# A change to a kernel

A Trainium2 kernel in raw Bass. Each change is traced through the code before it is run; then its result is given, and at the end why.

## The inputs

From the reference program:

~~~python
D_MODEL = 2048
BATCH = 1
SEQ = 256
DEPTH = 1
HEAD_DIM = 128
D_MIX = D_MODEL
N_MIX_HEADS = D_MIX // HEAD_DIM
N_GMLP_GROUPS = N_MIX_HEADS // 4
N_RET_HEADS = (N_MIX_HEADS - N_GMLP_GROUPS) // 2
N_MLA_HEADS = N_MIX_HEADS - N_GMLP_GROUPS - N_RET_HEADS
RET_WIDTH = N_RET_HEADS * HEAD_DIM
MLA_WIDTH = N_MLA_HEADS * HEAD_DIM
GMLP_WIDTH = N_GMLP_GROUPS * HEAD_DIM
Q_LORA_RANK = D_MODEL // 4
KV_LORA_RANK = 512
QK_NOPE_DIM = 128
QK_ROPE_DIM = 64
V_HEAD_DIM = HEAD_DIM
QK_HEAD_DIM = QK_NOPE_DIM + QK_ROPE_DIM
CHUNK = 128
BLOCK_Q = 128
D_FF = ((8 * D_MODEL // 3 + 255) // 256) * 256
ROPE_BASE = 10000.0
EPS = 1e-6
IN_SIZES = [RET_WIDTH, RET_WIDTH, RET_WIDTH, RET_WIDTH,
            Q_LORA_RANK, KV_LORA_RANK, QK_ROPE_DIM,
            GMLP_WIDTH, GMLP_WIDTH]
IN_SPLITS = [int(s) for s in np.cumsum(IN_SIZES)[:-1]]
D_IN = int(sum(IN_SIZES))
kernel_name = "hybrid_retention_mla_gmlp_swiglu"
_drawn_inputs = setup_inputs
def setup_inputs(seed: int = 0) -> dict:
    key = jax.random.key(seed)
    ks = jax.random.split(key, 20)
    f32 = jnp.float32
    def w(k, shape, fan_in):
        return jax.random.normal(k, shape, f32) * (fan_in ** -0.5)
    def gain(k, shape):
        return 1.0 + 0.02 * jax.random.normal(k, shape, f32)
    L = DEPTH
    tri = jnp.tril(jnp.ones((CHUNK, CHUNK), f32))
    w_s = jax.random.normal(ks[10], (L, N_GMLP_GROUPS, CHUNK, CHUNK), f32) * (CHUNK ** -0.5) * tri
    return {
        "x": jax.random.normal(ks[0], (BATCH, SEQ, D_MODEL), f32),
        "positions": jnp.broadcast_to(jnp.arange(SEQ, dtype=jnp.int32), (BATCH, SEQ)),
        "attn_norm": gain(ks[1], (L, D_MODEL)),
        "w_in": w(ks[2], (L, D_MODEL, D_IN), D_MODEL),
        "mla_q_norm": gain(ks[3], (L, Q_LORA_RANK)),
        "w_uq": w(ks[4], (L, Q_LORA_RANK, N_MLA_HEADS * QK_HEAD_DIM), Q_LORA_RANK),
        "mla_kv_norm": gain(ks[5], (L, KV_LORA_RANK)),
        "w_ukv": w(ks[6], (L, KV_LORA_RANK, N_MLA_HEADS * (QK_NOPE_DIM + V_HEAD_DIM)), KV_LORA_RANK),
        "gmlp_v_norm": gain(ks[7], (L, GMLP_WIDTH)),
        "gmlp_w_s": w_s,
        "gmlp_b_s": 1.0 + 0.02 * jax.random.normal(ks[11], (L, N_GMLP_GROUPS, CHUNK), f32),
        "mix_norm": gain(ks[12], (L, D_MIX)),
        "w_out": w(ks[13], (L, D_MIX, D_MODEL), D_MIX),
        "ffn_norm": gain(ks[14], (L, D_MODEL)),
        "w_gate": w(ks[15], (L, D_MODEL, D_FF), D_MODEL),
        "w_up": w(ks[16], (L, D_MODEL, D_FF), D_MODEL),
        "w_down": w(ks[17], (L, D_FF, D_MODEL), D_FF),
        "final_norm": gain(ks[18], (D_MODEL,)),
    }
def setup_inputs(seed=0):
    import zlib
    import numpy as np
    out = dict(_drawn_inputs(seed))
    spreads = {}
    factors = {'mla_q_norm': 6.444,
     'mla_kv_norm': 4.258,
     'gmlp_v_norm': 8.0,
     'gmlp_b_s': 8.0,
     'mix_norm': 4.099,
     'ffn_norm': 4.75,
     'final_norm': 2.828}
    for name, (base, spread) in spreads.items():
        noise = np.random.default_rng([zlib.crc32(name.encode()), seed]).standard_normal(out[name].shape)
        drawn = base * np.exp(spread * noise) if base else spread * noise
        out[name] = __import__('jax').numpy.asarray(drawn.astype(out[name].dtype))
    for name, factor in factors.items():
        out[name] = (out[name] * factor).astype(out[name].dtype)
    return out
~~~

## The kernel

This version passes the check below. Parts that the changes do not touch are left out, as marked.

~~~python
from contextlib import ExitStack
import numpy as np
import concourse.bass as bass
from concourse import mybir
F32 = mybir.dt.float32
F32R = mybir.dt.float32r
I32 = mybir.dt.int32
ACT = mybir.ActivationFunctionType
ALU = mybir.AluOpType
AX = mybir.AxisListType
P = 128
TOK = 2
D = 2048
KT = D // P
COLS = 512
KC = 4
RING = 4
AHEAD = 3
# ... lines 19 to 21 left out
D_FF = 5632
FS = D_FF // COLS
HKT = D_FF // P
# ... lines 25 to 35 left out
FF0 = 66
FB = KT // 2
DN0 = FF0 + FS * FB
N_CHUNKS = DN0 + HKT
SUMS = (0, 2, 4, 5)
NS = len(SUMS)
BY_DMA = 7
DQ = HKT // 2
DSUMS = (0, 4, 7, 10, 13, 16)
DNS = len(DSUMS)
# ... lines 46 to 77 left out
for _step, _pairs in ((58, (0, 1)), (59, (2, 3)), (62, (4,)), (63, (5,)), (FF0, (6, 7))):
    put(_step, *(("xs2" if _pair in SUMS else "xt2", _pair) for _pair in _pairs))
# ... lines 80 to 83 left out
def ring(n):
    return n - sum(FF0 + BY_DMA + FB * i < n for i in range(FS))
def slot_user(n):
    r = ring(n) - RING
    return next(m for m in range(n) if ring(m) == r and not (FF0 <= m < DN0 and (m - FF0) % FB == BY_DMA))
def read_by(engine, n):
    return sum(engine in READERS[u[0]] for u in ORDER[:n + 1])
def build(nc, t):
    with ExitStack() as ctx:
        base = (nc.sbuf_base + 31) // 32 * 32
        def at(name, offset, shape, dt=F32):
            return nc.alloc_sbuf_tensor_at(name, [P, *shape], dt, offset=base + offset)
        def sem(name):
            return ctx.enter_context(nc.semaphore(name))
        K = 1024
        raw = [at(f"raw{i}", 8 * K * i, [KC, COLS]) for i in range(RING)]
        w_lo = [at(f"w_lo{i}", 8 * K * i, [KC, COLS], F32R) for i in range(RING)]
        w_hi = [at(f"w_hi{i}", 32 * K + 8 * K * i, [KC, COLS], F32R) for i in range(RING)]
        t_sum = [at(f"t_sum{i}", 64 * K + 8 * K * i, [4, COLS]) for i in range(2)]
# ... lines 103 to 112 left out
        for p in range(FB):
            blocks = [7, P] if p in SUMS else [2, 2 * P]
            size = 4 * blocks[0] * blocks[1]
            xp_hi.append(at(f"xp_hi{p}", offset, blocks, F32R))
            xp_lo.append(at(f"xp_lo{p}", offset + size, blocks, F32R))
# ... lines 118 to 120 left out
        hid = at("hid", H0, [HKT, 2 * P])
        ti_sum = [at(f"ti_sum{i}", H0 + 8 * K * i, [4, COLS]) for i in range(2)]
        ti_lo = [at(f"ti_lo{i}", H0 + 8 * K * i, [4, COLS], F32R) for i in range(2)]
        ti_hi = [at(f"ti_hi{i}", H0 + 16 * K + 8 * K * i, [4, COLS], F32R) for i in range(2)]
        xi = [at(f"xi{i}", 64 * K + 4 * K * i, [8, P]) for i in range(NI)]
        xi_hi = [at(f"xi_hi{i}", H0 + 51 * K + 512 + 4 * K * i, [4, P], F32R) for i in range(NI)]
        xi_lo = [at(f"xi_lo{i}", H0 + 53 * K + 512 + 4 * K * i, [4, P], F32R) for i in range(NI)]
        mix_in = at("mix_in", 144 * K, [4, COLS])
        mix = at("mix", H0 + 44 * K, [4, COLS])
        gate = at("gate", H0 + 52 * K, [TOK, COLS])
        xf = at("xf", H0 + 56 * K, [8, P])
        xo_hi = [at(f"xo_hi{i}", 112 * K + 8 * K * i, [8, P], F32R) for i in range(RING)]
        xo_lo = [at(f"xo_lo{i}", 116 * K + 8 * K * i, [8, P], F32R) for i in range(RING)]
        sf = at("sf", 144 * K, [4, P])
        yT_hi = at("yT_hi", H0, [KT, 2 * P], F32R)
        yT_lo = at("yT_lo", H0 + 16 * K, [KT, 2 * P], F32R)
        ckT_hi, ckT_lo = at("ckT_hi", H0 + 8 * K, [4, 2 * P], F32R), at("ckT_lo", H0 + 24 * K, [4, 2 * P], F32R)
        cqT_hi, cqT_lo = at("cqT_hi", H0 + 12 * K, [4, 2 * P], F32R), at("cqT_lo", H0 + 28 * K, [4, 2 * P], F32R)
        Z0 = 64 * K
        z_ret = at("z_ret", Z0, [TOK, 3072])
        y_ret, v_mla, z_v, z_g = (z_ret[:, :, 768 * j:768 * (j + 1)] for j in range(4))
        sq_mla = z_v
        wsT = z_ret[:, 0, 2304:2816].rearrange("p (g c) -> p g c", g=GH)
# ... lines 144 to 186 left out
        S = at("stats", SM + 1664, [192])
# ... lines 188 to 209 left out
        ps = ctx.enter_context(nc.psum_tensor("ps", [P, 8, 512], F32))
        bank = [ps[:, i, :] for i in range(8)]
# ... lines 212 to 214 left out
        raw_in = [sem(f"raw_in{i}") for i in range(4)]
# ... lines 216 to 223 left out
        hi_ready, lo_ready = sem("hi_ready"), sem("lo_ready")
        chunk_used = sem("chunk_used")
# ... lines 226 to 236 left out
        sum_step, tops_hi = sem("sum_step"), sem("tops_hi")
# ... lines 238 to 242 left out
        turned, hid_kept = sem("turned"), sem("hid_kept")
        xo_split, xo_step, xo_made = sem("xo_split"), sem("xo_step"), sem("xo_made")
# ... lines 245 to 273 left out
        def _(sp):
            def load(n, slot, src):
                sp.wait_ge(chunk_used, n - (RING - 1))
                k, c = src.shape[1], src.shape[2]
                sp.dma_start(raw[slot][:, 0:k, 0:c], src).then_inc(raw_in[slot], 16)
            def load_rows(n, slot, src):
                sp.wait_ge(chunk_used, n - (RING - 1))
                sp.dma_start(raw[slot][:].rearrange("p a b -> p (a b)").unsqueeze(1), src).then_inc(raw_in[slot], 16)
# ... lines 282 to 289 left out
            sp.dma_start(raw[3][:].rearrange("p a b -> p (a b)").unsqueeze(1), w_i3[:, 3:4, :]).then_inc(raw_in[3], 16)
# ... lines 291 to 320 left out
            def load_ring(n, src):
                sp.wait_ge(chunk_used, slot_user(n) + 1)
                sp.dma_start(raw[ring(n) % 4][:].rearrange("p a b -> p (a b)").unsqueeze(1), src).then_inc(raw_in[ring(n) % 4], 16)
            def load_apart(i):
# ... lines 325 to 328 left out
                else:
                    sp.wait_ge(chunk_used, FF0 + FB * i)
                sp.dma_start(d_raw[:].rearrange("p a b -> p (a b)").unsqueeze(1),
                             w_gu[:, FB * i + BY_DMA:FB * i + BY_DMA + 1, :]).then_inc(d_in, 16)
# ... lines 333 to 351 left out
        def _(pool):
# ... lines 353 to 363 left out
            parts, rest = [], 2.0 * np.pi
# ... lines 365 to 395 left out
        def _(act):
# ... lines 397 to 436 left out
            def in_hi(n):
                slot, s = n % 4, in_sum(n)
                act.wait_ge(raw_in[slot], 16 * (n // 4 + 1))
                blocks = slice(0, 4) if s is None else slice(1, 4)
# ... lines 441 to 479 left out
            for n in range(FB - AHEAD, C0):
# ... lines 481 to 483 left out
                if g and p == 4:
# ... lines 485 to 487 left out
                    nc.scalar.activation(mix_in[:, 0, :], bank[4], ACT.Copy).then_inc(in_mix_first, 1)
                if p < FB - 1:
# ... lines 490 to 496 left out
                    if n in (13, 14):
# ... lines 498 to 501 left out
                        nc.scalar.activation(cols, cols, ACT.Copy, scale=nx.r[:, b:b + 1]).then_inc(z_scaled, 1)
# ... lines 503 to 509 left out
            for n in range(C0, UQ0):
# ... lines 511 to 523 left out
                for u in UNITS.get(n, []):
                    kind, h = u
                    if kind == "rt":
                        nc.scalar.activation(qkT[:].rearrange("p a b -> p (a b)"), unit(u)[:], ACT.Copy).then_inc(unit_act, 1)
                    elif kind == "ro":
                        nc.scalar.activation(y_ret[:, :, h * P:(h + 1) * P],
                                             unit(u)[:, 0:256].rearrange("p (t d) -> p t d", t=TOK),
                                             ACT.Copy).then_inc(unit_act, 1)
# ... lines 532 to 550 left out
            for n in range(UQ0, G0):
                j, h = n - UQ0, 2 * ((n - UQ0) % 3)
                b0 = 2 * (n % 2)
                if n == UQ0:
                    for b in range(2):
                        nc.scalar.activation(pe[:, :, 6 + b, :], z_c[:, :, 2 * COLS:2 * COLS + PE_W], ACT.Copy).then_inc(kpe_put, 1)
# ... lines 557 to 563 left out
                act.wait_ge(chunk_used, n + 1)
                if n < UKV0:
                    nc.scalar.activation(pe[:, :, h:h + 2, :],
                                         bank[b0 + 1][:, 0:256].rearrange("p (t a b) -> p t a b", t=TOK, a=2),
                                         ACT.Copy).then_inc(proj_free, 1)
                else:
                    nc.scalar.activation(v_mla[:, :, h * P:(h + 2) * P],
                                         bank[b0 + 1][:].rearrange("p (t d) -> p t d", t=TOK),
                                         ACT.Copy).then_inc(proj_free, 1)
# ... lines 573 to 577 left out
                for u in UNITS.get(n, []):
# ... lines 579 to 583 left out
                    elif kind == "pt":
                        nc.scalar.activation(peT[:, 2 * j:2 * j + 2, :].rearrange("p a b -> p (a b)"), unit(u)[:],
                                             ACT.Copy).then_inc(unit_act, 1)
# ... lines 587 to 604 left out
            def prep_hi(i, q, parts="bt"):
                r, p = ring(FF0 + FB * i + q), q % FB
                slot = r % 4
                if "b" in parts:
                    act.wait_ge(raw_in[slot], 16 * (r // 4 + 1))
                if p not in SUMS:
                    nc.scalar.activation(w_hi[slot][:], raw[slot][:], ACT.Copy).then_inc(hi_ready, 1)
                    return
                s, done = SUMS.index(p), SUMS.index(p) + NS * (q // FB)
                if "b" in parts:
                    nc.scalar.activation(w_hi[slot][:, 1:4, :], raw[slot][:, 1:4, :], ACT.Copy).then_inc(hi_ready, 1)
                if "t" not in parts:
                    return
                act.wait_ge(sum_step, i * (3 * NS) + 3 * (done + 1))
                nc.scalar.activation(t_hi[s % 2][:], t_sum[s % 2][:], ACT.Copy).then_inc(tops_hi, 1)
            x2_step = {55 + 1: 0, 57: 1, 61: 2, 65: 3}
            for n in range(G0, FF0):
# ... lines 622 to 628 left out
                if n + AHEAD >= FF0:
                    prep_hi(0, n + AHEAD - FF0, "b" if n == FF0 - 1 else "bt")
                elif n != MID:
                    high(n + AHEAD)
                if n in XS_SPLIT:
                    s = XS_SPLIT[n]
                    act.wait_ge(xs_sum, 3 * s + 3)
                    nc.scalar.activation(xp_hi[SUMS[s]][:], xf[:, 1:8, :], ACT.Copy).then_inc(xs_hi, 1)
                for u in UNITS.get(n, []):
                    kind, h = u
                    if kind == "ms":
                        act.wait_ge(masked, h + 1)
                        for b, cols in ((1, slice(0, 256)), (0, slice(256, 384))):
                            nc.scalar.activation(probs[:, cols], probs[:, cols], ACT.Exp, bias=nmax[:, b:b + 1],
                                                 scale=QK ** -0.5, accum_out=psums[:, b:b + 1]).then_inc(exped, 1)
                    elif kind == "ptr":
                        nc.scalar.activation(pT[:], unit(u)[:, 0:384], ACT.Copy).then_inc(unit_act, 1)
                    elif kind == "mo":
                        o = unit(u)
                        act.wait_ge(inverted, h + 1)
                        for b in range(TOK):
                            ins = nc.scalar.activation(y_mla[:, b, h * P:(h + 1) * P], o[:, b * P:(b + 1) * P], ACT.Copy,
                                                       scale=rinv[:, 2 * (h % 3) + b:2 * (h % 3) + b + 1])
                        ins.then_inc(unit_act, 1)
                    elif kind == "yt":
                        split_hi(u, yT_hi, G_MIX)
                    elif kind == "xt2":
                        split_pair_hi(u, unit(u))
                    elif kind == "xs2":
                        fill_sums(u, unit(u))
                if n == MID:
                    high(n + AHEAD)
# ... lines 661 to 670 left out
                    root(ngm, 1, P)
                if n in x2_step:
                    s = x2_step[n]
                    for b in range(TOK):
                        act.wait_ge(acc_free, ACC_O + 2 * s + b + 1)
                        if s + b:
# ... lines 677 to 707 stand in the diff
                                         scale=-1.0).then_inc(negated, 1)
            def ffn(i, first=False, last=False):
                for p in range(FB):
                    if p == 0 and first:
                        for j, u in enumerate(UNITS[FF0]):
                            act.wait_ge(unit_filled, INDEX[u] + 1)
# ... lines 714 to 720 stand in the diff
                            act.wait_ge(mixed, i * 2)
                        nc.scalar.activation(mix[:, 0, :], bank[4], ACT.Copy).then_inc(mix_first, 1)
                    if p == FB - 1:
                        if first:
                            act.wait_ge(nx2.ready, 1)
                        for b in range(TOK):
# ... lines 727 to 740 stand in the diff
            ffn(FS - 1, last=True)
            nc.scalar.activation(nx3.rms[:, 0:1], eps, ACT.Sqrt).then_inc(table_set, 1)
            def square_bank(h, b, up):
                done = 4 * h + 2 * b + up
                if done == 3:
                    act.wait_ge(chunk_used, DN0 + DQ)
                else:
                    act.wait_ge(down_done, done + (1 if h == 0 else 0))
                if done >= 2:
                    act.wait_ge(nx3.squared, done - 1)
                c = 4 * b + 2 * h + up
                nc.scalar.activation(junk_f[:, done % 2, :], bank[2 * up + b], ACT.Square,
                                     accum_out=ss_x3[:, c:c + 1]).then_inc(nx3.squared, 1)
# ... lines 754 to 760 stand in the diff
                    act.wait_ge(mix_done, 2 * (FS + h) + 1)
                    act.wait_ge(mixed, 2 * (FS + h))
                    nc.scalar.activation(mix[:, 0, :], bank[4], ACT.Copy).then_inc(mix_first, 1)
                if m == DQ - 1:
                    for b in range(TOK):
                        for up in range(2):
                            square_bank(0, b, up)
                if m + AHEAD < 2 * DQ:
                    down_hi(m + AHEAD)
            for b in range(TOK):
# ... lines 771 to 780 left out
                nc.scalar.activation(cols, cols, ACT.Copy, scale=nx3.r[:, b:b + 1]).then_inc(scaled_act, 1)
# ... lines 782 to 784 left out
        def _(dve):
# ... lines 786 to 791 left out
            def low(n, k=KC, c=COLS):
                dve.wait_ge(hi_ready, n + 1)
                nc.vector.tensor_tensor(w_lo[n % 4][:, 0:k, 0:c], raw[n % 4][:, 0:k, 0:c],
                                        w_hi[n % 4][:, 0:k, 0:c].bitcast(F32), ALU.subtract).then_inc(lo_ready, 1)
# ... lines 796 to 798 left out
            def split_lo(u, dst, hi, gain):
                b, kt = filled(u), 2 * u[1]
                dve.wait_ge(unit_act, read_by("a", INDEX[u]))
                for k in (kt, kt + 1):
                    ins = nc.vector.scalar_tensor_tensor(
                        out=dst[:, k, :], in0=b[:, (k - kt) * 256:(k - kt + 1) * 256],
                        scalar=gcols[:, gain + k:gain + k + 1], in1=hi[:, k, :].bitcast(F32),
                        op0=ALU.mult, op1=ALU.subtract)
                ins.then_inc(unit_dve, 1)
            def sum_heads(norm, squares_of, heads):
                dve.wait_ge(norm.squared, 1)
                nc.vector.tensor_reduce(norm.ss.rearrange("p (t h) -> p t h", t=TOK),
                                        squares_of.rearrange("p t (h d) -> p t h d", h=heads),
                                        AX.X, ALU.add).then_inc(norm.summed, 1)
# ... lines 813 to 816 left out
            def scale_heads(norm, y, heads):
                v = y.rearrange("p t (h d) -> p t h d", h=heads)
                r = norm.r.rearrange("p (t h) -> p t h", t=TOK).unsqueeze(3).to_broadcast([P, TOK, heads, P])
# ... lines 820 to 822 left out
            def split_x_lo(k):
# ... lines 824 to 827 left out
                if k in IN_SUMS:
                    nc.vector.tensor_tensor(xT_lo[:, 2 * k:2 * k + 2, :].rearrange("p a b -> p (a b)"),
                                            xi[IN_SUMS.index(k)][:, 0:4, :].rearrange("p a b -> p (a b)"),
                                            xT_hi[:, 2 * k:2 * k + 2, :].rearrange("p a b -> p (a b)").bitcast(F32),
                                            ALU.subtract).then_inc(xT_made, 1)
# ... lines 833 to 841 left out
            def x_sums(s):
                a = xi[s]
                dve.wait_ge(xi_filled, s + 1)
                nc.vector.tensor_tensor(a[:, 4:6, :], a[:, 0:4:3, :], a[:, 1:2, :].to_broadcast([P, 2, P]),
                                        ALU.subtract).then_inc(xi_step, 1)
                dve.wait_ge(xi_step, 3 * s + 1)
                nc.vector.tensor_tensor(a[:, 6, :], a[:, 5, :], a[:, 0, :], ALU.add).then_inc(xi_step, 1)
                dve.wait_ge(xi_step, 3 * s + 2)
                nc.vector.tensor_tensor(a[:, 7, :], a[:, 2, :], a[:, 6, :], ALU.subtract).then_inc(xi_step, 1)
            def x_sums_lo(s):
                dve.wait_ge(xi_sums_hi, s + 1)
                nc.vector.tensor_tensor(xi_lo[s][:], xi[s][:, 4:8, :], xi_hi[s][:].bitcast(F32),
                                        ALU.subtract).then_inc(xi_made, 1)
            def in_lo(n):
                slot, s = n % 4, in_sum(n)
                if s is None:
                    dve.wait_ge(hi_ready, n + 1)
                    nc.vector.tensor_tensor(w_lo[slot][:], raw[slot][:], w_hi[slot][:].bitcast(F32),
                                            ALU.subtract).then_inc(lo_ready, 1)
                    return
                t_in, t_in_lo, t_in_hi = ti_sum[s % 2], ti_lo[s % 2], ti_hi[s % 2]
                t1, t3, t2, t4 = (t_in[:, j, :] for j in range(4))
                b12, b22, b21 = raw[slot][:, 0, :], raw[slot][:, 2, :], raw[slot][:, 3, :]
                dve.wait_ge(raw_in[slot], 16 * (n // 4 + 1))
                nc.vector.tensor_tensor(t_in[:, 0:2, :], raw[slot][:, 1:3, :],
                                        b12.unsqueeze(1).to_broadcast([P, 2, COLS]), ALU.add).then_inc(in_sum_step, 1)
                dve.wait_ge(in_sum_step, 3 * s + 1)
                nc.vector.tensor_tensor(t2, t1, b22, ALU.add).then_inc(in_sum_step, 1)
                dve.wait_ge(in_sum_step, 3 * s + 2)
                nc.vector.tensor_tensor(t4, t2, b21, ALU.add).then_inc(in_sum_step, 1)
                dve.wait_ge(in_sum_step, 3 * s + 3)
                dve.wait_ge(hi_ready, n + 1)
# ... lines 874 to 876 left out
                nc.vector.tensor_tensor(t_in_lo[:], t_in[:], t_in_hi[:].bitcast(F32), ALU.subtract).then_inc(lo_ready, 1)
            def in_mix_sums(g):
# ... lines 879 to 881 left out
                nc.vector.tensor_tensor(v, mix_in[:, 0, :], bank[5], ALU.subtract).then_inc(in_mix_step, 1)
                dve.wait_ge(in_mix_step, 3 * g - 2)
                nc.vector.tensor_tensor(u3_u4, ps[:, 6:8, :], v.unsqueeze(1).to_broadcast([P, 2, COLS]),
                                        ALU.add).then_inc(in_mix_step, 1)
                dve.wait_ge(in_mix_step, 3 * g - 1)
                nc.vector.tensor_tensor(v, bank[7], mix_in[:, 1, :], ALU.add).then_inc(in_mix_step, 1)
            def in_mix_banks(g, half):
                if half == 0:
                    dve.wait_ge(in_part_done, g)
                else:
                    dve.wait_ge(chunk_used, FB * g + 6)
                    dve.wait_ge(in_mix_step, 3 * g)
                banks = ps[:, 2 * half:2 * half + 2, :]
                nc.vector.tensor_tensor(banks, banks, mix_in[:, 2 * half:2 * half + 2, :],
                                        ALU.subtract if half else ALU.add).then_inc(in_mixed, 1)
            split_x_lo(0)
            for k, (j, made) in enumerate(zip(FIRST, (first_lo, first_lo, first_lo, lo_ready))):
                if k < 3:
                    dve.wait_ge(first_hi, k + 1)
                else:
                    dve.wait_ge(hi_ready, 1)
                nc.vector.tensor_tensor(w_lo[0][:, j, :], raw[0][:, j, :], w_hi[0][:, j, :].bitcast(F32),
                                        ALU.subtract).then_inc(made, 1)
            for n in (1, 2):
                split_x_lo(n)
                for j, hi, count, made in ((0, half_hi, n, half_lo), (2, hi_ready, n + 1, lo_ready)):
                    dve.wait_ge(hi, count)
                    nc.vector.tensor_tensor(w_lo[n][:, j:j + 2, :], raw[n][:, j:j + 2, :],
                                            w_hi[n][:, j:j + 2, :].bitcast(F32), ALU.subtract).then_inc(made, 1)
# ... lines 911 to 932 left out
            for n in range(C0, UQ0):
# ... lines 934 to 943 left out
                if 0 <= h < RH:
# ... lines 945 to 958 left out
                    nc.vector.tensor_tensor(rot[:], rot[:], rot_t[:], ALU.add).then_inc(rotated, 1)
# ... lines 960 to 969 left out
            for n in range(UQ0, G0):
# ... lines 971 to 977 left out
                if n != UKV0:
                    low(n + AHEAD, c=width(n + AHEAD))
                else:
                    dve.wait_ge(proj_free, 6)
                    dve.wait_ge(kpe_put, 2)
                    for b in range(TOK):
                        for half, other in ((0, 32), (32, 0)):
                            nc.vector.tensor_tensor(pe_t[:, b, :, half:half + 32], pe[:, b, :, other:other + 32],
                                                    sin_m[:, b, half:half + 32].unsqueeze(1).to_broadcast([P, 8, 32]), ALU.mult).then_inc(dve_step, 1)
                            step += 1
                    dve.wait_ge(dve_step, step)
                    for b in range(TOK):
                        ins = nc.vector.tensor_tensor(pe[:, b], pe[:, b], cos_m[:, b, :].unsqueeze(1).to_broadcast([P, 8, PE_W]), ALU.mult)
                    then(ins)
                    nc.vector.tensor_tensor(pe[:], pe[:], pe_t[:], ALU.add).then_inc(pe_rotated, 1)
                    low(n + AHEAD, c=width(n + AHEAD))
                for u in UNITS.get(n, []):
                    if u[0] == "ck":
                        split_lo(u, ckT_lo, ckT_hi, G_KV)
                    elif u[0] == "yt":
                        split_lo(u, yT_lo, yT_hi, G_MIX)
            def split_pair_lo(u, b):
                pair = u[1]
                dve.wait_ge(unit_act, read_by("a", INDEX[u]))
                for j in range(2):
                    k = 2 * pair + j
                    ins = nc.vector.scalar_tensor_tensor(
                        out=xp_lo[pair][:, j, :], in0=b[:, j * 256:(j + 1) * 256],
                        scalar=gcols[:, G_FFN + k:G_FFN + k + 1], in1=xp_hi[pair][:, j, :].bitcast(F32),
                        op0=ALU.mult, op1=ALU.subtract)
                ins.then_inc(unit_dve, 1)
            def add_sums(u):
                s = SUMS.index(u[1])
                dve.wait_ge(unit_act, read_by("a", INDEX[u]))
                a21, a11, a12, a22 = (xf[:, j, :] for j in range(4))
                s1, n2, s3, s4 = (xf[:, j, :] for j in range(4, 8))
                nc.vector.tensor_tensor(s1, a22, a21, ALU.subtract).then_inc(xs_sum, 1)
                nc.vector.tensor_tensor(s3, a11, a21, ALU.subtract)
                dve.wait_ge(xs_sum, 3 * s + 1)
                nc.vector.tensor_tensor(n2, s1, a11, ALU.add).then_inc(xs_sum, 1)
                dve.wait_ge(xs_sum, 3 * s + 2)
                nc.vector.tensor_tensor(s4, a12, n2, ALU.subtract).then_inc(xs_sum, 1)
            def split_sums(s):
# ... lines 1021 to 1027 stand in the diff
                    dve.wait_ge(hi_ready, r + 1)
                    nc.vector.tensor_tensor(w_lo[slot][:], raw[slot][:], w_hi[slot][:].bitcast(F32),
                                            ALU.subtract).then_inc(lo_ready, 1)
                    return
                s, done = SUMS.index(p) % 2, SUMS.index(p) + NS * (q // FB)
                t1, t3, t2, t4 = (t_sum[s][:, j, :] for j in range(4))
                b12, b22, b21 = raw[slot][:, 0, :], raw[slot][:, 2, :], raw[slot][:, 3, :]
                if "s" in parts:
# ... lines 1036 to 1053 stand in the diff
            out_step = {56: 0, 57: 1, 61: 2, 65: 3}
            for n in range(G0, FF0):
                if n in out_step:
                    s = out_step[n]
                    dve.wait_ge(acc_done, DONE_O + s + 1)
                    for b in range(TOK):
                        if b:
                            dve.wait_ge(chunk_used, n + 1)
                        cols = xin[:, b, s * COLS:(s + 1) * COLS]
                        nc.vector.tensor_tensor(cols, bank[2 * (s % 2) + b][:], cols, ALU.add).then_inc(acc_free, 1)
                if n == O0:
# ... lines 1065 to 1071 stand in the diff
                    split_sums(XS_SPLIT[n])
                h = n - MS0 - 1
                if 0 <= h < MH:
                    dve.wait_ge(exped, 2 * h + 2)
                    nc.vector.reciprocal(rinv[:, 2 * (h % 3):2 * (h % 3) + 2], psums).then_inc(inverted, 1)
                for u in UNITS.get(n, []):
                    kind, h = u
                    if kind == "ms":
# ... lines 1080 to 1083 left out
                        ins = nc.vector.tensor_tensor(probs[:, P:3 * P].rearrange("p (a c) -> p a c", a=2),
                                                      b[:, P:3 * P].rearrange("p (a c) -> p a c", a=2),
                                                      causal[:].unsqueeze(1).to_broadcast([P, 2, P]), ALU.add)
# ... lines 1087 to 1091 left out
                    elif kind == "gs":
# ... lines 1093 to 1095 left out
                        for j in range(2):
                            g = 2 * h + j
                            cols = z_gu[:, :, g * P:(g + 1) * P]
                            nc.vector.scalar_tensor_tensor(
                                out=cols, in0=b[:, j * 256:(j + 1) * 256].rearrange("p (t c) -> p t c", t=TOK),
                                scalar=gcols[:, G_BS + g:G_BS + g + 1], in1=cols, op0=ALU.add, op1=ALU.mult).then_inc(gm_sum, 1)
                        dve.wait_ge(gm_sum, 2 * h + 2)
                        dve.sem_inc(unit_dve, 1)
                    elif kind == "yt":
                        split_lo(u, yT_lo, yT_hi, G_MIX)
                    elif kind == "xt2":
                        split_pair_lo(u, filled(u))
                    elif kind == "xs2":
                        add_sums(u)
                if n == MID:
                    low(n + AHEAD)
# ... lines 1112 to 1116 left out
                if n == G0 + 6:
                    dve.wait_ge(vgain_in, 16)
                    nc.vector.tensor_tensor(z_gv[:], z_gv[:], vgain.unsqueeze(1).to_broadcast([P, TOK, COLS]),
# ... lines 1120 to 1127 left out
            def mix_sums(i):
# ... lines 1129 to 1131 left out
                nc.vector.tensor_tensor(v, mix[:, 0, :], bank[5], ALU.subtract).then_inc(mix_step, 1)
                dve.wait_ge(mix_step, i * 3 + 1)
                nc.vector.tensor_tensor(u3_u4, ps[:, 6:8, :], v.unsqueeze(1).to_broadcast([P, 2, COLS]),
                                        ALU.add).then_inc(mix_step, 1)
                dve.wait_ge(mix_step, i * 3 + 2)
                nc.vector.tensor_tensor(v, bank[7], mix[:, 1, :], ALU.add).then_inc(mix_step, 1)
            def mix_banks(i, half, used):
                if half == 0:
                    dve.wait_ge(part_done, i + 1)
                else:
                    dve.wait_ge(chunk_used, used)
                    dve.wait_ge(mix_step, i * 3 + 3)
                banks = ps[:, 2 * half:2 * half + 2, :]
                nc.vector.tensor_tensor(banks, banks, mix[:, 2 * half:2 * half + 2, :],
# ... lines 1146 to 1152 stand in the diff
                if q not in DSUMS:
                    dve.wait_ge(hi_ready, r + 1)
                    nc.vector.tensor_tensor(w_lo[slot][:], raw[slot][:], w_hi[slot][:].bitcast(F32),
                                            ALU.subtract).then_inc(lo_ready, 1)
                    dve.wait_ge(xo_split, m + down_sums_before(m) + 1)
                    nc.vector.tensor_tensor(xo_lo[m % 4][:, 0:4, :], x, xo_hi[m % 4][:, 0:4, :].bitcast(F32),
                                            ALU.subtract).then_inc(xo_made, 1)
                    return
                s = down_sums_before(m)
# ... lines 1162 to 1189 stand in the diff
                dve.wait_ge(xo_split, m + s + 2)
                nc.vector.tensor_tensor(xo_lo[m % 4][:, 4:8, :], sf[:], xo_hi[m % 4][:, 4:8, :].bitcast(F32),
                                        ALU.subtract).then_inc(xo_made, 1)
            def ffn(i, first=False, last=False):
                for p in range(FB):
                    if p == 0 and first:
# ... lines 1196 to 1205 stand in the diff
                            if b == 0:
                                dve.wait_ge(ffn_done, i * 3 + 3)
                            else:
                                dve.wait_ge(chunk_used, i * FB + (FF0 + FB))
# ... lines 1210 to 1224 stand in the diff
                        nc.vector.tensor_reduce(nx2.ss, ss_x2.rearrange("p (t s) -> p t s", t=TOK), AX.X,
                                                ALU.add).then_inc(nx2.summed, 1)
                        invert(nx2)
            ffn(0, first=True)
            for i in range(1, FS - 1):
                ffn(i)
            ffn(FS - 1, last=True)
            def residual(h, half):
                i, col = FS + h, 1024 * h + COLS * half
# ... lines 1234 to 1236 left out
                parts = mix[:, 2 * half:2 * half + 2, :]
                nc.vector.tensor_tensor(parts, parts, xin[:, :, col:col + COLS],
                                        ALU.subtract if half else ALU.add).then_inc(res_step, 1)
                dve.wait_ge(res_step, 2 * h + half + 1)
            def gain_bank(h, b, up):
                col = 1024 * h + COLS * up
                nc.vector.tensor_tensor(xin[:, b, col:col + COLS], bank[2 * up + b], fnorm[:, col:col + COLS],
                                        ALU.mult).then_inc(gained, 1)
            for m in range(2 * DQ):
                h, q = divmod(m, DQ)
                if q == DSUMS[-1]:
                    mix_sums(FS + h)
                    residual(h, 0)
                    mix_banks(FS + h, 0, None)
                    residual(h, 1)
                    mix_banks(FS + h, 1, DN0 + m + 2)
                if m == DQ - 1:
# ... lines 1254 to 1258 left out
                if m + AHEAD < 2 * DQ:
                    down_lo(m + AHEAD)
            for b in range(TOK):
                for up in range(2):
                    dve.wait_ge(nx3.squared, 4 + 2 * b + up + 1)
                    if up:
                        nc.vector.tensor_reduce(nx3.ss[:, b:b + 1], ss_x3[:, 4 * b:4 * b + 4], AX.X,
                                                ALU.add).then_inc(nx3.summed, 1)
# ... lines 1267 to 1274 left out
        def _(pe_):
# ... lines 1276 to 1279 left out
            def rows(n, b, src_hi, src_lo, kts, banks, start, stop, width=COLS, first=0):
                cols = slice(b * P, (b + 1) * P)
# ... lines 1282 to 1286 left out
            def chunk(n, src_hi, src_lo, kts, banks, start, stop, width=COLS, free=None, i=0, body=0, done=None):
                pe_.wait_ge(lo_ready, i * body + (n + 1))
                for b in range(TOK):
# ... lines 1290 to 1292 left out
                    if b == 0 and stop:
                        mm.then_inc(done or acc_done, 1)
                    if b == 0 and n == MID:
                        run_units(n)
                mm.then_inc(chunk_used, 1)
# ... lines 1298 to 1407 left out
            def in_side(n, b, half, kts, start=False, stop=False, resumed=False):
                slot, pair, toks = n % 4, IN_ORDER[n // FB][n % FB], slice(b * P, (b + 1) * P)
                blocks = [2 * j + 1 - half for j in kts]
# ... lines 1411 to 1492 left out
            for n in range(UQ0, G0):
# ... lines 1494 to 1514 left out
                for b in range(TOK):
                    toks = slice(b * P, (b + 1) * P)
                    for k in range(4):
                        parts = [m[:, k, 0:2 * head_w].rearrange("p (h c) -> p h c", h=2)[:, :, off:off + rest] for m in (hi, lo)]
# ... lines 1519 to 1694 left out
            last = range(2 * DQ - 3, 2 * DQ)
# ... lines 1696 to 1752 left out
~~~

## The check

Each version is built for the chip and then run in the instruction-level simulator with its race detector on. The run must end, and the outputs must be finite and agree with the reference within bounds. A version can fail by a data race, a semaphore race, a deadlock, NaN or inf, wrong values, a read of memory that it has not written, or a refusal by the build. The simulator fills memory that was never written with NaN and refuses most reads of bytes that still belong to an earlier tile.

## Change 1, to the kernel above

~~~diff
--- before.py
+++ after.py
@@ -677,31 +677,33 @@
                             act.wait_ge(nx2.squared, 2 * s + b)
                         nc.scalar.activation(sq_g[:, 0, :], xin[:, b, s * COLS:(s + 1) * COLS], ACT.Square,
                                              accum_out=ss_x2[:, b * 4 + s:b * 4 + s + 1]).then_inc(nx2.squared, 1)
-            def keep_hidden(i, banks):
-                for u in range(2):
+            def keep_hidden(i, units=(0, 1)):
+                for u in units:
                     act.wait_ge(turned, i * 2 + (u - 1))
                     nc.scalar.activation(hid[:, bass.ds(i * 4 + (2 * u - 4), 2), :].rearrange("p a b -> p (a b)"),
-                                         bank[banks[u]], ACT.Copy).then_inc(hid_kept, 1)
+                                         bank[3], ACT.Copy).then_inc(hid_kept, 1)
             def down_sums_before(m):
                 return sum(d % DQ in DSUMS for d in range(m))
-            def down_hi(m):
+            def down_hi(m, parts="bt"):
                 r, q = ring(DN0 + m), m % DQ
                 slot = r % 4
-                act.wait_ge(raw_in[slot], 16 * (r // 4 + 1))
-                blocks = slice(1, 4) if q in DSUMS else slice(0, 4)
-                nc.scalar.activation(w_hi[slot][:, blocks, :], raw[slot][:, blocks, :], ACT.Copy).then_inc(hi_ready, 1)
-                act.wait_ge(hid_kept, 2 * FS if q >= DQ - 2 else 2 * FS - 2)
-                nc.scalar.activation(xo_hi[m % 4][:, 0:4, :].rearrange("p a b -> p (a b)"),
-                                     hid[:, 2 * q:2 * q + 2, :].rearrange("p a b -> p (a b)"), ACT.Copy).then_inc(xo_split, 1)
-                if q in DSUMS:
+                if "b" in parts:
+                    act.wait_ge(raw_in[slot], 16 * (r // 4 + 1))
+                    blocks = slice(1, 4) if q in DSUMS else slice(0, 4)
+                    nc.scalar.activation(w_hi[slot][:, blocks, :], raw[slot][:, blocks, :], ACT.Copy).then_inc(hi_ready, 1)
+                    act.wait_ge(hid_kept, 2 * FS if q >= DQ - 2 else 2 * FS - 2)
+                    nc.scalar.activation(xo_hi[m % 4][:, 0:4, :].rearrange("p a b -> p (a b)"),
+                                         hid[:, 2 * q:2 * q + 2, :].rearrange("p a b -> p (a b)"), ACT.Copy).then_inc(xo_split, 1)
+                if "t" in parts and q in DSUMS:
                     s = down_sums_before(m)
                     act.wait_ge(sum_step, 3 * (NS * FS + s + 1))
                     nc.scalar.activation(t_hi[s % 2][:], t_sum[s % 2][:], ACT.Copy).then_inc(tops_hi, 1)
                     act.wait_ge(xo_step, 3 * (s + 1))
                     nc.scalar.activation(xo_hi[m % 4][:, 4:8, :], sf[:], ACT.Copy).then_inc(xo_split, 1)
-            def prep_apart(i):
+            def apart_hi(i):
                 act.wait_ge(d_in, 16 * (i + 1))
                 nc.scalar.activation(d_hi[:], d_raw[:], ACT.Copy).then_inc(d_hi_made, 1)
+            def apart_negated(i):
                 act.wait_ge(d_hi_made, i + 1)
                 for half in (slice(0, 2), slice(2, 4)):
                     nc.scalar.activation(d_lo[:, half, :], d_hi[:, half, :].bitcast(F32), ACT.Copy,
@@ -714,7 +716,7 @@
                             split_pair_hi(u, late_bank[j])
                         prep_hi(i, 2, "t")
                     elif p == 0:
-                        keep_hidden(i, (3, 3))
+                        keep_hidden(i, (0,))
                     if p == SUMS[-1]:
                         act.wait_ge(mix_done, i * 2 + 1)
                         if not first:
@@ -727,14 +729,32 @@
                             act.wait_ge(ffn_done, i * 3 + (b + 1))
                             nc.scalar.activation(gate[:, b, :], bank[b], ACT.Silu,
                                                  scale=nx2.r[:, b:b + 1]).then_inc(gate_set, 1)
-                    if last and p + AHEAD >= FB:
-                        down_hi(p + AHEAD - FB)
-                    elif p + AHEAD != BY_DMA:
-                        prep_hi(i, p + AHEAD)
-                    if p == (3 if first else 2):
-                        prep_apart(i)
+                    q = p + AHEAD
+                    if q == BY_DMA:
+                        if last:
+                            down_hi(0, "b")
+                        else:
+                            prep_hi(i, FB, "b")
+                    elif q == FB:
+                        if last:
+                            down_hi(0, "t")
+                        else:
+                            prep_hi(i, FB, "t")
+                    elif last and q > FB:
+                        down_hi(q - FB)
+                    elif q in SUMS:
+                        prep_hi(i, q, "b")
+                        if p == (2 if first else 1):
+                            apart_negated(i)
+                        prep_hi(i, q, "t")
+                    else:
+                        prep_hi(i, q)
                     if first and p == 0:
                         root(nx2, 1, D)
+                    elif p == 0:
+                        keep_hidden(i, (1,))
+                    if p == (1 if first else 0):
+                        apart_hi(i)
             ffn(0, first=True)
             for i in range(1, FS - 1):
                 ffn(i)
@@ -754,7 +774,7 @@
             for m in range(2 * DQ):
                 h, q = divmod(m, DQ)
                 if m == 0:
-                    keep_hidden(FS, (3, 3))
+                    keep_hidden(FS)
                     act.wait_ge(chunk_used, DN0)
                     act.dma_start(fnorm[:], t["final_norm"].partition_broadcast(P)).then_inc(fnorm_in, 16)
                 if q == DSUMS[-1]:
@@ -1021,7 +1041,7 @@
                 dve.wait_ge(xs_hi, s + 1)
                 nc.vector.tensor_tensor(xp_lo[SUMS[s]][:], xf[:, 1:8, :], xp_hi[SUMS[s]][:].bitcast(F32),
                                         ALU.subtract).then_inc(xs_made, 1)
-            def prep_lo(i, q, parts="sl"):
+            def prep_lo(i, q, parts="swl"):
                 r, p = ring(FF0 + FB * i + q), q % FB
                 slot = r % 4
                 if p not in SUMS:
@@ -1036,18 +1056,22 @@
                     dve.wait_ge(raw_in[slot], 16 * (r // 4 + 1))
                     if p == SUMS[-1]:
                         dve.wait_ge(chunk_used, i * FB + (FF0 + SUMS[1] + 1))
+                    if q == FB:
+                        dve.wait_ge(chunk_used, i * FB + (FF0 + SUMS[2] + 1))
                     nc.vector.tensor_tensor(t_sum[s][:, 0:2, :], raw[slot][:, 1:3, :],
                                             b12.unsqueeze(1).to_broadcast([P, 2, COLS]), ALU.add).then_inc(sum_step, 1)
                     dve.wait_ge(sum_step, i * (3 * NS) + (3 * done + 1))
                     nc.vector.tensor_tensor(t2, t1, b22, ALU.add).then_inc(sum_step, 1)
                     dve.wait_ge(sum_step, i * (3 * NS) + (3 * done + 2))
                     nc.vector.tensor_tensor(t4, t2, b21, ALU.add).then_inc(sum_step, 1)
+                if "w" in parts or "l" in parts:
+                    dve.wait_ge(sum_step, i * (3 * NS) + (3 * done + 3))
+                    dve.wait_ge(hi_ready, r + 1)
+                if "w" in parts:
+                    nc.vector.tensor_tensor(w_lo[slot][:, 1:4, :], raw[slot][:, 1:4, :], w_hi[slot][:, 1:4, :].bitcast(F32),
+                                            ALU.subtract)
                 if "l" not in parts:
                     return
-                dve.wait_ge(sum_step, i * (3 * NS) + (3 * done + 3))
-                dve.wait_ge(hi_ready, r + 1)
-                nc.vector.tensor_tensor(w_lo[slot][:, 1:4, :], raw[slot][:, 1:4, :], w_hi[slot][:, 1:4, :].bitcast(F32),
-                                        ALU.subtract)
                 dve.wait_ge(tops_hi, i * NS + (done + 1))
                 nc.vector.tensor_tensor(t_lo[s][:], t_sum[s][:], t_hi[s][:].bitcast(F32),
                                         ALU.subtract).then_inc(lo_ready, 1)
@@ -1065,7 +1089,7 @@
                     invert(nmla)
                     scale_heads(nmla, y_mla[:], MH).then_inc(mla_ready, 1)
                 if n + AHEAD >= FF0:
-                    prep_lo(0, n + AHEAD - FF0, "s" if n == FF0 - 1 else "sl")
+                    prep_lo(0, n + AHEAD - FF0, "s" if n == FF0 - 1 else "swl")
                 elif n != MID:
                     low(n + AHEAD)
                 if n in XS_SPLIT:
@@ -1146,7 +1170,7 @@
                                         ALU.subtract if half else ALU.add).then_inc(mixed, 1)
             def down_sums_before(m):
                 return sum(d % DQ in DSUMS for d in range(m))
-            def down_lo(m):
+            def down_lo(m, parts="swl"):
                 r, q = ring(DN0 + m), m % DQ
                 slot = r % 4
                 x = hid[:, 2 * q:2 * q + 2, :].rearrange("p a (t c) -> p (a t) c", t=TOK)
@@ -1162,28 +1186,33 @@
                 t1, t3, t2, t4 = (t_sum[s % 2][:, j, :] for j in range(4))
                 b12, b22, b21 = raw[slot][:, 0, :], raw[slot][:, 2, :], raw[slot][:, 3, :]
                 before = 3 * (NS * FS + s)
-                dve.wait_ge(raw_in[slot], 16 * (r // 4 + 1))
-                nc.vector.tensor_tensor(t_sum[s % 2][:, 0:2, :], raw[slot][:, 1:3, :],
-                                        b12.unsqueeze(1).to_broadcast([P, 2, COLS]), ALU.add).then_inc(sum_step, 1)
-                dve.wait_ge(sum_step, before + 1)
-                nc.vector.tensor_tensor(t2, t1, b22, ALU.add).then_inc(sum_step, 1)
-                dve.wait_ge(sum_step, before + 2)
-                nc.vector.tensor_tensor(t4, t2, b21, ALU.add).then_inc(sum_step, 1)
-                s3_s1, n2, s4 = sf[:, 0:2, :], sf[:, 2, :], sf[:, 3, :]
-                dve.wait_ge(xo_split, m + s + 1)
-                if s:
-                    dve.wait_ge(xo_made, DSUMS[(s - 1) % DNS] + DQ * ((s - 1) // DNS) + 1)
-                nc.vector.tensor_tensor(s3_s1, x[:, 0:4:3, :], x[:, 1:2, :].to_broadcast([P, 2, P]),
-                                        ALU.subtract).then_inc(xo_step, 1)
-                dve.wait_ge(xo_step, 3 * s + 1)
-                nc.vector.tensor_tensor(n2, sf[:, 1, :], x[:, 0, :], ALU.add).then_inc(xo_step, 1)
-                dve.wait_ge(xo_step, 3 * s + 2)
-                nc.vector.tensor_tensor(s4, x[:, 2, :], n2, ALU.subtract).then_inc(xo_step, 1)
-                dve.wait_ge(sum_step, before + 3)
-                dve.wait_ge(hi_ready, r + 1)
-                nc.vector.tensor_tensor(w_lo[slot][:, 1:4, :], raw[slot][:, 1:4, :], w_hi[slot][:, 1:4, :].bitcast(F32),
-                                        ALU.subtract)
-                nc.vector.tensor_tensor(xo_lo[m % 4][:, 0:4, :], x, xo_hi[m % 4][:, 0:4, :].bitcast(F32), ALU.subtract)
+                if "s" in parts:
+                    dve.wait_ge(raw_in[slot], 16 * (r // 4 + 1))
+                    nc.vector.tensor_tensor(t_sum[s % 2][:, 0:2, :], raw[slot][:, 1:3, :],
+                                            b12.unsqueeze(1).to_broadcast([P, 2, COLS]), ALU.add).then_inc(sum_step, 1)
+                    dve.wait_ge(sum_step, before + 1)
+                    nc.vector.tensor_tensor(t2, t1, b22, ALU.add).then_inc(sum_step, 1)
+                    dve.wait_ge(sum_step, before + 2)
+                    nc.vector.tensor_tensor(t4, t2, b21, ALU.add).then_inc(sum_step, 1)
+                    s3_s1, n2, s4 = sf[:, 0:2, :], sf[:, 2, :], sf[:, 3, :]
+                    dve.wait_ge(hid_kept, 2 * FS - 2)
+                    if s:
+                        dve.wait_ge(xo_made, DSUMS[(s - 1) % DNS] + DQ * ((s - 1) // DNS) + 1)
+                    nc.vector.tensor_tensor(s3_s1, x[:, 0:4:3, :], x[:, 1:2, :].to_broadcast([P, 2, P]),
+                                            ALU.subtract).then_inc(xo_step, 1)
+                    dve.wait_ge(xo_step, 3 * s + 1)
+                    nc.vector.tensor_tensor(n2, sf[:, 1, :], x[:, 0, :], ALU.add).then_inc(xo_step, 1)
+                    dve.wait_ge(xo_step, 3 * s + 2)
+                    nc.vector.tensor_tensor(s4, x[:, 2, :], n2, ALU.subtract).then_inc(xo_step, 1)
+                if "w" in parts:
+                    dve.wait_ge(sum_step, before + 3)
+                    dve.wait_ge(hi_ready, r + 1)
+                    nc.vector.tensor_tensor(w_lo[slot][:, 1:4, :], raw[slot][:, 1:4, :], w_hi[slot][:, 1:4, :].bitcast(F32),
+                                            ALU.subtract)
+                    dve.wait_ge(xo_split, m + s + 1)
+                    nc.vector.tensor_tensor(xo_lo[m % 4][:, 0:4, :], x, xo_hi[m % 4][:, 0:4, :].bitcast(F32), ALU.subtract)
+                if "l" not in parts:
+                    return
                 dve.wait_ge(tops_hi, NS * FS + s + 1)
                 nc.vector.tensor_tensor(t_lo[s % 2][:], t_sum[s % 2][:], t_hi[s % 2][:].bitcast(F32),
                                         ALU.subtract).then_inc(lo_ready, 1)
@@ -1196,10 +1225,15 @@
                         for j, u in enumerate(UNITS[FF0]):
                             dve.wait_ge(unit_filled, INDEX[u] + 1)
                             split_pair_lo(u, late_bank[j])
-                        prep_lo(i, 2, "l")
+                        prep_lo(i, 2, "wl")
                     if p == SUMS[-1]:
+                        ahead = (lambda parts: down_lo(0, parts)) if last else (lambda parts: prep_lo(i, FB, parts))
+                        ahead("s")
                         mix_sums(i)
+                        ahead("w")
                         mix_banks(i, 0, None)
+                        mix_banks(i, 1, i * FB + (FF0 + 7))
+                        ahead("l")
                     if p == FB - 1:
                         for b in range(TOK):
                             dve.wait_ge(gate_set, i * 2 + (b + 1))
@@ -1210,15 +1244,9 @@
                             nc.vector.scalar_tensor_tensor(out=gate[:, b, :], in0=bank[2 + b],
                                                            scalar=nx2.r[:, b:b + 1], in1=gate[:, b, :],
                                                            op0=ALU.mult, op1=ALU.mult).then_inc(hid_made, 1)
-                    if last and p + AHEAD >= FB:
+                    if p + AHEAD > FB and last:
                         down_lo(p + AHEAD - FB)
-                        if p == SUMS[-1]:
-                            mix_banks(i, 1, i * FB + (FF0 + 7))
-                    elif p == SUMS[-1]:
-                        prep_lo(i, p + AHEAD, "s")
-                        mix_banks(i, 1, i * FB + (FF0 + 7))
-                        prep_lo(i, p + AHEAD, "l")
-                    elif p + AHEAD != BY_DMA:
+                    elif p + AHEAD not in (BY_DMA, FB):
                         prep_lo(i, p + AHEAD)
                     if first and p == 0:
                         dve.wait_ge(nx2.squared, 8)
~~~

### Trace

1. Hunks in order.
   - ACT `keep_hidden`: takes `units` and always reads bank 3.
   - ACT `down_hi`: split into "b" (w_hi, xo_hi[0:4], `hi_ready`, `xo_split`) and "t" (t_hi, xo_hi[4:8], `tops_hi`, `xo_split`).
   - ACT `prep_apart`: becomes `apart_hi` and `apart_negated`.
   - ACT `ffn`: unit 0 is kept at the start of p 0 and unit 1 after the prep. Chunk 8 (or down chunk 0) gets "b" at p = 4 and "t" at p = 5. The apart preparation moves.
   - ACT tail: `keep_hidden(FS)`.
   - DVE `prep_lo`: parts "s", "w", "l", with a new `chunk_used` wait for `q == FB`.
   - DVE call at FF0-1 and p = 0: "s", then "wl".
   - DVE `down_lo`: same parts. Its `xo_split` wait before the sf sums becomes `hid_kept >= 2 * FS - 2`.
   - DVE `ffn` at p = 5: `ahead("s")`, `mix_sums`, `ahead("w")`, both `mix_banks`, `ahead("l")`. The end-of-p calls skip 7 and 8.

2. Ring numbers. For n = 66 + 8i + q with q <= 7, `ring(n)` = 66 + 7i + q. Chunk q = 8 has ring 73 + 7i. For i = 0, q = 0..6 use slots 2, 3, 0, 1, 2, 3, 0, and q = 8 uses slot 1. For i = 10, chunk q is n = 146 + q with ring 136 + q. Down chunk 0 is n = 154, ring 143, slot 3.

3. Does the earlier "b" break `hi_ready` counts? ACT increments for q = 3 (p 0), 4 (p 1), 5 (p 2), 6 (p 3), 8 (p 4), 9 (p 6), 10 (p 7). Ring order is unchanged. At p = 7, q = 10 is not in `SUMS`, so the default "bt" is used and `q % FB` = 2 still takes the sums path. On the last trip p = 6 and 7 call `down_hi(1)` and `down_hi(2)`. Counts agree.

4. Can w_hi be overwritten early at p = 4? `raw_in[slot]` for q = 8 needs `chunk_used >= slot_user(n) + 1`. Ring 73 + 7i minus 4 is 69 + 7i, chunk q = 3. That chunk was the slot's last user, so `act.wait_ge(raw_in[slot], 16 * (r // 4 + 1))` covers w_hi.

5. Does the split `keep_hidden` deadlock? Unit 0 waits `turned >= 2i - 1`, unit 1 `turned >= 2i`. Between them is only `prep_hi(i, 3)`, whose raw load needs ring 65 + 7i; for i >= 1 that is q = 6 of the previous group, already past. `hid_kept` still rises in order. The PE lines that fill bank 3 are left out; the printed lines show no cycle.

6. Apart chunk. `apart_hi(i)` waits `d_in >= 16 * (i + 1)`; for i >= 1 its load waits `chunk_used >= FF0 + FB * i`, the end of the previous group's chunk 7. `apart_negated` waits `d_hi_made >= i + 1` and follows `apart_hi` on ACT at p 1 (first: p 1 then p 2). Counts hold. The load's place in SP order is left out.

7. Does the new DVE order at p = 5 stall? "s" waits raw and, for `q == FB`, `chunk_used`. `mix_sums` needs ACT's `mix_first`, which ACT issues before its "t". `mix_banks(i, 1, 8i + 73)` needs chunk 6, whose low half was made at p = 3. "l" needs `tops_hi`, and ACT's "t" needs only the `sum_step` from "s" (and `xo_step` on the last trip). "w" needs `hi_ready >= r + 1` and, on the last trip, `xo_split >= 1`, both given at ACT's p = 4. No cycle.

8. The `hid_kept >= 20` replacement: ffn groups 1..10 give 20 increments, covering hid blocks 0..39. `DQ` = 22 and `DSUMS` ends at 16, so x reads at most block 33. This closes. sf is guarded by `xo_made` of the previous summed chunk when s > 0.

9. Reuse of t_sum, group by group. `s` = `SUMS.index(p) % 2`: q = 0 and 4 use t_sum[0], q = 2 and 5 use t_sum[1].
   - q = 4: its raw slot's former user is q = 0. Covered.
   - q = 5: the slot's former user is q = 1, but t_sum[1] was used by q = 2. `chunk_used >= i * FB + (FF0 + SUMS[1] + 1)` covers it.
   - q = 8: the slot's former user is q = 3, but t_sum[0] was used by q = 4. The new line `chunk_used >= i * FB + (FF0 + SUMS[2] + 1)` covers it.
   - q = 10: the slot's former user is q = 5, the last user of t_sum[1]. Covered.
   These waits stand before the first t_sum write and are for PE's use. They fit t_lo sharing t_sum's bytes, as w_lo shares raw (both `8 * K * i`) and ti_lo shares ti_sum (both `H0 + 8 * K * i`). The line declaring t_lo is left out.

10. Now the last group, i = 10. `ahead` is `down_lo(0, parts)`. With s = 0 its "s" part writes `t_sum[s % 2][:, 0:2, :]`, that is t_sum[0], last used by chunk q = 4 (n = 150). Which wait orders it after PE's read in chunk 150? The part starts with only `dve.wait_ge(raw_in[slot], 16 * (r // 4 + 1))`. Ring 143 - 4 = 139 is n = 149, chunk q = 3, so the load proves `chunk_used >= 150`. Chunk q = 4 finished means `chunk_used >= 151`. The q = 8 path asks for exactly that count; `down_lo` has no such line.

11. Could an earlier DVE wait cover it? On the last trip: p = 1 prepares q = 4. p = 2 waits `chunk_used >= 149` (chunk 2). p = 3 prepares q = 6, slot user q = 2. p = 4 does nothing, since `p + AHEAD` = 7 is skipped. At p = 5 `ahead("s")` comes first. Before the change `mix_sums(i)` came first and consumed mix[0], which ACT copies only after `mix_done >= 2i + 1`, PE progress into the later chunks. The move took that order away. `hid_kept >= 20` stands after the t_sum writes and comes from p = 0, so it helps nothing.

12. Could ACT's side order it? DVE's "s" waits on neither `hi_ready` nor `xo_split`, and ACT at p = 4 waits only on the same raw slot and hid. PE publishes the end of chunk 150 through `chunk_used`. The engines are independent and are ordered by semaphores alone, as the Trainium skill's architecture overview states. DVE may thus write blocks 0 and 1 of t_sum[0] while PE's chunk 150 reads t_lo[0]. The SP lines of the down loads are left out; the printed `load_ring` gives only the count above.

13. A second place: `down_hi(0, "b")` at p = 4 writes xo_hi[0] at 112K to 116K, and it used to follow the `mix_done` wait at p = 5. The xp offsets are left out, so an overlap with an xp pair still being read can be neither shown nor excluded.

14. Weighing. Counts, ordering of parts and progress hold. The certain gap is the last group's early t_sum[0] write, guarded for `q == FB` but not for down chunk 0. The values might survive if the DMA is slow, but the race detector should meet the unordered accesses first. The remaining doubt is the unseen t_lo address and SP lines. The forecast is a data race on t_sum[0]/t_lo[0].

Verdict before the run: it fails with a data race (chance of passing: 22 in 100).

### Result

The version failed with a data race.

~~~text
RaceCondition: Single-core race (core 0)
WRITE(t_sum0_61) without proper synchronization with prior op READ(t_lo0_63) which is PE instruction #3908, but this WRITE is only synchronized with PE instructions through #3900.
Prior Instruction I-8155 :  PE Matmult out=[dt.float32@ps_set+3584:[[4096, 128], [1, 512]]] in=[dt.float32r@t_lo0_63_set:[[2048, 128], [1, 512]], dt.float32r@xp_hi4_82_set+384:[[896, 128], [1, 128]]] start_tensor_calc=False stop_tensor_calc=False tile_size=(128, 128) tile_position=(0, 0) 
Current Instruction I-3276 : DVE TensorTensor wait:S[raw_in3]>=576 out=[dt.float32@t_sum0_61_set:[[2048, 128], [1, 1024]]] in=[dt.float32@raw3_52_set+512:[[2048, 128], [1, 1024]], dt.float32@raw3_52_set:[[2048, 128], [0, 2], [1, 512]]] op=AluOpType.add  update:S[sum_step]++1
~~~

## Trying a fix

Step 10 found it. `S[raw_in3]>=576` is `16 * (143 // 4 + 1)`, the load wait of down chunk 0; the `t_sum0` write follows it while PE #3908 still reads `t_lo0` with `xp_hi4`, chunk 150. The part needs `chunk_used >= 151`, as the `q == FB` path has.

~~~diff
--- before.py
+++ after.py
@@ -1189,4 +1189,6 @@
                 if "s" in parts:
                     dve.wait_ge(raw_in[slot], 16 * (r // 4 + 1))
+                    if m == 0:
+                        dve.wait_ge(chunk_used, (FS - 1) * FB + (FF0 + SUMS[2] + 1))
                     nc.vector.tensor_tensor(t_sum[s % 2][:, 0:2, :], raw[slot][:, 1:3, :],
                                             b12.unsqueeze(1).to_broadcast([P, 2, COLS]), ALU.add).then_inc(sum_step, 1)
~~~

The wait asks for 80 + 71 = 151, the end of chunk 150, before the first `t_sum[0]` write. Its inputs were prepared at p = 1, so no cycle appears. `t_hi[0]` follows through `sum_step`. Later summed down chunks reuse a half whose user precedes their slot's former user. The early `xo_hi[0]` write at p = 4, whose neighbours' offsets are left out, and the unseen PE order of the last group remain the main risks, so a pass is likely but not sure. Chance of passing: 80 in 100.

The patched version failed with a data race.

~~~text
RaceCondition: Single-core race (core 0)
WRITE(sf_118) without proper synchronization with prior op READ(xp_hi5_84) which is PE instruction #3938, but this WRITE is only synchronized with PE instructions through #3921.
Prior Instruction I-8187 :  PE Matmult out=[dt.float32@ps_set+1024:[[4096, 128], [1, 512]]] in=[dt.float32r@w_lo1_54_set+1024:[[2048, 128], [1, 512]], dt.float32r@xp_hi5_84_set+768:[[896, 128], [1, 128]]] start_tensor_calc=False stop_tensor_calc=False tile_size=(128, 128) tile_position=(0, 0) 
Current Instruction I-3283 : DVE TensorTensor wait:S[hid_kept]>=20 out=[dt.float32@sf_118_set:[[512, 128], [1, 256]]] in=[dt.float32@hid_90_set:[[11264, 128], [384, 2], [1, 128]], dt.float32@hid_90_set+128:[[11264, 128], [0, 2], [1, 128]]] op=AluOpType.subtract  update:S[xo_step]++1
~~~

### A second try, on top of the first

The first fault is gone: the `t_sum0` write no longer appears, and another fault that it hid shows. In the same "s" part, the first subtract into `sf` waits only `S[hid_kept]>=20`. `sf` starts at 144K and meets `xp_hi5`, which PE #3938 reads with `w_lo1`. Slot 1 is ring 136 + 5 = 141, chunk n = 151, so DVE needs `chunk_used >= 152`; the first repair gives 151, PE through #3921. Before the change this write came after `mix_sums(i)` and `mix_banks(i, 0, None)`; `ahead("s")` moved it in front of both. With `sf` left at 144K, the repair has to put the `sf` sums behind chunk 151. A wait in "s" would hold `mix_sums` back, which the left-out PE lines may not allow. The "l" part follows `mix_banks(i, 1, i * FB + (FF0 + 7))`, whose count is 153.

~~~diff
--- before.py
+++ after.py
@@ -1197,14 +1197,4 @@
                     dve.wait_ge(sum_step, before + 2)
                     nc.vector.tensor_tensor(t4, t2, b21, ALU.add).then_inc(sum_step, 1)
-                    s3_s1, n2, s4 = sf[:, 0:2, :], sf[:, 2, :], sf[:, 3, :]
-                    dve.wait_ge(hid_kept, 2 * FS - 2)
-                    if s:
-                        dve.wait_ge(xo_made, DSUMS[(s - 1) % DNS] + DQ * ((s - 1) // DNS) + 1)
-                    nc.vector.tensor_tensor(s3_s1, x[:, 0:4:3, :], x[:, 1:2, :].to_broadcast([P, 2, P]),
-                                            ALU.subtract).then_inc(xo_step, 1)
-                    dve.wait_ge(xo_step, 3 * s + 1)
-                    nc.vector.tensor_tensor(n2, sf[:, 1, :], x[:, 0, :], ALU.add).then_inc(xo_step, 1)
-                    dve.wait_ge(xo_step, 3 * s + 2)
-                    nc.vector.tensor_tensor(s4, x[:, 2, :], n2, ALU.subtract).then_inc(xo_step, 1)
                 if "w" in parts:
                     dve.wait_ge(sum_step, before + 3)
@@ -1216,4 +1206,14 @@
                 if "l" not in parts:
                     return
+                s3_s1, n2, s4 = sf[:, 0:2, :], sf[:, 2, :], sf[:, 3, :]
+                dve.wait_ge(hid_kept, 2 * FS - 2)
+                if s:
+                    dve.wait_ge(xo_made, DSUMS[(s - 1) % DNS] + DQ * ((s - 1) // DNS) + 1)
+                nc.vector.tensor_tensor(s3_s1, x[:, 0:4:3, :], x[:, 1:2, :].to_broadcast([P, 2, P]),
+                                        ALU.subtract).then_inc(xo_step, 1)
+                dve.wait_ge(xo_step, 3 * s + 1)
+                nc.vector.tensor_tensor(n2, sf[:, 1, :], x[:, 0, :], ALU.add).then_inc(xo_step, 1)
+                dve.wait_ge(xo_step, 3 * s + 2)
+                nc.vector.tensor_tensor(s4, x[:, 2, :], n2, ALU.subtract).then_inc(xo_step, 1)
                 dve.wait_ge(tops_hi, NS * FS + s + 1)
                 nc.vector.tensor_tensor(t_lo[s % 2][:], t_sum[s % 2][:], t_hi[s % 2][:].bitcast(F32),
~~~

For down chunk 0 the `sf` sums now follow the wait for 153, past chunk 151 and its reads of `xp_hi5`. ACT's "t" then waits on `xo_step` until chunk 152 ends; ACT has issued `mix_first` before that, and chunk 152's operands were prepared at p = 3, so no cycle is printed. The counts of `xo_step`, `tops_hi` and `xo_split` stay the same. A hidden overlap of `xo_hi[0]` or a left-out PE wait is the remaining risk. Chance of passing: 84 in 100.

The patched version passed the check.

The run confirms both repairs together; the patched version was not run on a chip. The patch cures the faults. For `sf` it orders more than the reported read asks for: that read needs 152, and the "l" part follows a wait for 153. The offsets of the xp pairs are left out. It gives up the first `sf` sums ahead of the mixing, so ACT's "t" for down chunk 0 now comes behind chunk 152. In every later summed down chunk the `sf` sums also move behind the "w" part, which the fault did not ask for. The reason against a wait in "s" guessed at left-out PE lines. No run tested the second patch alone.

## Why change 1 failed

The deciding rule, that semaphores alone order engines, is in the Trainium skill's architecture overview. A raw load proves PE's reads only through the last reader of its own slot, while `t_sum[0]` and `sf` each have a later reader in other bytes: chunk 150 and chunk 151.

For `sf` the rule is that tensors placed by offset over the same bytes share their readers: its first write must be ordered after the last matmul that reads those bytes of the xp pair beneath it, by its own wait or by an earlier one.

Before the change, `mix_sums(i)` and `mix_banks(i, 0, None)` ran first on the last trip, and their waits likely covered both chunks (the PE signals are left out). On a chip DVE could overwrite either operand during the matmul: wrong values when timing allows (not run).

The trace in hindsight. Steps 10 to 12 decided the first fault: the load proves 150, chunk q = 4 needs 151. The first result settles step 9's doubt that t_lo shares t_sum's bytes.

Step 13 is false in "writes xo_hi[0] at 112K to 116K": the "b" part writes blocks 0:4, 112K to 114K. Its suspected overlap rested on left-out offsets; the patched version keeps that write and passes, so it is no fault there.

Step 8 gave `sf` only the `xo_made` guard for s > 0 and left the first `sf` write, s = 0, without one. That write was the second fault, so step 8's "This closes" and step 14's "ordering of parts" that "hold" are false for `sf`. Step 11's earlier protection rested partly on unseen PE lines.

To carry over. When work on a shared buffer is moved ahead of other waits, find the buffer's last reader separately from the last reader of its input slot, and check every branch, including the last trip that calls a different function. List all buffers that a removed or overtaken wait protected, those that share bytes by offset included, not just the operand it names.
